# Final down-projection pair, last norm and output store reworked into two token halves

A Trainium2 kernel in raw Bass, reviewed for correctness before it was run.

## The reference

~~~python
import math
import jax, jax.numpy as jnp
from jax import lax
import numpy as np
D_MODEL = 1024
BATCH = 1
SEQ = 512
DEPTH = 2
N_MIXERS = 2
N_SSM_LAYERS = (DEPTH + 1) // 2
N_ATTN_LAYERS = DEPTH // 2
SSM_EXPAND = 2
D_INNER = SSM_EXPAND * D_MODEL
SSM_HEAD_DIM = 64
SSM_HEADS = D_INNER // SSM_HEAD_DIM
SSM_GROUPS = 8
SSM_STATE = 128
SSM_CONV = 4
SSM_CHUNK = 128
SSM_CONV_DIM = D_INNER + 2 * SSM_GROUPS * SSM_STATE
SSM_IN_DIM = 2 * D_INNER + 2 * SSM_GROUPS * SSM_STATE + SSM_HEADS
ATTN_HEAD_DIM = 64
ATTN_HEADS = D_MODEL // (2 * ATTN_HEAD_DIM)
ATTN_V_DIM = 2 * ATTN_HEAD_DIM
Q_BLOCK = 128
D_FF = 2816
FFN_CONV = 3
RMS_EPS = 1e-6
kernel_name = "hybrid_ssd_diffattn_convffn"
def rmsnorm(x, g):
    xf = x.astype(jnp.float32)
    y = xf * lax.rsqrt(jnp.mean(xf * xf, axis=-1, keepdims=True) + RMS_EPS)
    return (y * g.astype(jnp.float32)).astype(x.dtype)
def causal_dwconv(x, w, b):
    k_w = w.shape[0]
    s = x.shape[1]
    xp = jnp.pad(x, ((0, 0), (k_w - 1, 0), (0, 0)))
    y = xp[:, 0:s] * w[0]
    for k in range(1, k_w):
        y = y + xp[:, k:k + s] * w[k]
    return y + b
def ssd_chunked(xh, dA, Bm, Cm):
    b, s, h, p = xh.shape
    g, n = Bm.shape[2], Bm.shape[3]
    r = h // g
    l = SSM_CHUNK
    c = s // l
    x = xh.reshape(b, c, l, g, r, p)
    A = dA.reshape(b, c, l, g, r).transpose(0, 1, 3, 4, 2)
    Bc = Bm.reshape(b, c, l, g, n)
    Cc = Cm.reshape(b, c, l, g, n)
    A_cs = jnp.cumsum(A, axis=-1)
    causal = jnp.tril(jnp.ones((l, l), dtype=bool))
    seg = A_cs[..., :, None] - A_cs[..., None, :]
    L = jnp.exp(jnp.where(causal, seg, -jnp.inf))
    CB = jnp.einsum('bclgn,bcsgn->bcgls', Cc, Bc)
    y_diag = jnp.einsum('bcgls,bcgrls,bcsgrp->bclgrp', CB, L, x)
    decay = jnp.exp(A_cs[..., -1:] - A_cs)
    states = jnp.einsum('bcsgn,bcgrs,bcsgrp->bcgrpn', Bc, decay, x)
    chunk_decay = jnp.exp(A_cs[..., -1])
    def step(carry, inp):
        st, dec = inp
        return carry * dec[..., None, None] + st, carry
    init = jnp.zeros_like(states[:, 0])
    _, prev = lax.scan(step, init, (states.transpose(1, 0, 2, 3, 4, 5),
                                    chunk_decay.transpose(1, 0, 2, 3)))
    prev = prev.transpose(1, 0, 2, 3, 4, 5)
    y_off = jnp.einsum('bclgn,bcgrpn,bcgrl->bclgrp', Cc, prev, jnp.exp(A_cs))
    return (y_diag + y_off).reshape(b, s, h, p)
def mamba2_mixer(u, w_in, conv_w, conv_b, dt_bias, A_log, D_skip, norm_g, w_out):
    b, s, _ = u.shape
    f32 = jnp.float32
    proj = jnp.einsum('bsd,de->bse', u, w_in)
    z, xBC, dt = jnp.split(proj, [D_INNER, D_INNER + SSM_CONV_DIM], axis=-1)
    xBC = jax.nn.silu(causal_dwconv(xBC, conv_w, conv_b))
    xs, Bm, Cm = jnp.split(xBC, [D_INNER, D_INNER + SSM_GROUPS * SSM_STATE], axis=-1)
    xs = xs.reshape(b, s, SSM_HEADS, SSM_HEAD_DIM).astype(f32)
    Bm = Bm.reshape(b, s, SSM_GROUPS, SSM_STATE).astype(f32)
    Cm = Cm.reshape(b, s, SSM_GROUPS, SSM_STATE).astype(f32)
    dt = jax.nn.softplus(dt.astype(f32) + dt_bias.astype(f32))
    A = -jnp.exp(A_log.astype(f32))
    y = ssd_chunked(xs * dt[..., None], dt * A, Bm, Cm)
    y = y + xs * D_skip.astype(f32)[:, None]
    y = y.reshape(b, s, D_INNER) * jax.nn.silu(z.astype(f32))
    yg = y.reshape(b, s, SSM_GROUPS, D_INNER // SSM_GROUPS)
    yg = yg * lax.rsqrt(jnp.mean(yg * yg, axis=-1, keepdims=True) + RMS_EPS)
    y = yg.reshape(b, s, D_INNER) * norm_g.astype(f32)
    return jnp.einsum('bse,ed->bsd', y.astype(u.dtype), w_out)
def alibi_slopes(h):
    return jnp.exp2(-8.0 * jnp.arange(1, h + 1, dtype=jnp.float32) / h)
def diff_attention(u, w_qkv, lq1, lk1, lq2, lk2, subln_g, w_out, lambda_init):
    b, s, _ = u.shape
    f32 = jnp.float32
    H, dh = ATTN_HEADS, ATTN_HEAD_DIM
    qkv = jnp.einsum('bsd,de->bse', u, w_qkv)
    q, k, v = jnp.split(qkv, 3, axis=-1)
    q = q.reshape(b, s, H, 2, dh)
    k = k.reshape(b, s, H, 2, dh)
    v = v.reshape(b, s, H, ATTN_V_DIM)
    lam = (jnp.exp(jnp.sum(lq1.astype(f32) * lk1.astype(f32)))
           - jnp.exp(jnp.sum(lq2.astype(f32) * lk2.astype(f32))) + lambda_init)
    scale = dh ** -0.5
    slopes = alibi_slopes(H)
    kpos = jnp.arange(s)
    n_blk = s // Q_BLOCK
    def block(i):
        start = i * Q_BLOCK
        qb = lax.dynamic_slice_in_dim(q, start, Q_BLOCK, axis=1)
        sc = jnp.einsum('bqhtd,bkhtd->bhtqk', qb, k).astype(f32) * scale
        qpos = start + jnp.arange(Q_BLOCK)
        dist = (qpos[:, None] - kpos[None, :]).astype(f32)
        bias = -slopes[:, None, None, None] * dist
        sc = jnp.where(dist >= 0, sc + bias, -jnp.inf)
        pr = jax.nn.softmax(sc, axis=-1)
        a = pr[:, :, 0] - lam * pr[:, :, 1]
        return jnp.einsum('bhqk,bkhe->bqhe', a.astype(v.dtype), v)
    out = lax.map(block, jnp.arange(n_blk))
    out = out.transpose(1, 0, 2, 3, 4).reshape(b, s, H, ATTN_V_DIM)
    out = rmsnorm(out, subln_g) * (1.0 - lambda_init)
    return jnp.einsum('bse,ed->bsd', out.reshape(b, s, H * ATTN_V_DIM), w_out)
def conv_ffn(u, w_up, conv_w, conv_b, w_down):
    h = jnp.einsum('bsd,df->bsf', u, w_up)
    h = causal_dwconv(h, conv_w, conv_b)
    gate, up = jnp.split(h, 2, axis=-1)
    return jnp.einsum('bsf,fd->bsd', jax.nn.silu(gate) * up, w_down)
def setup_inputs(seed: int = 0) -> dict:
    key = jax.random.key(seed)
    ks = jax.random.split(key, 24)
    f32 = jnp.float32
    def nrm(k, shape, scale):
        return jax.random.normal(k, shape, f32) * scale
    NS, NA = N_SSM_LAYERS, N_ATTN_LAYERS
    dt0 = jnp.exp(jax.random.uniform(ks[4], (NS, SSM_HEADS), f32, math.log(1e-3), math.log(1e-1)))
    return {
        "x": nrm(ks[0], (BATCH, SEQ, D_MODEL), 1.0),
        "ssm_w_in": nrm(ks[1], (NS, D_MODEL, SSM_IN_DIM), D_MODEL ** -0.5),
        "ssm_conv_w": nrm(ks[2], (NS, SSM_CONV, SSM_CONV_DIM), SSM_CONV ** -0.5),
        "ssm_conv_b": nrm(ks[3], (NS, SSM_CONV_DIM), 0.02),
        "ssm_dt_bias": dt0 + jnp.log(-jnp.expm1(-dt0)),
        "ssm_A_log": jnp.log(jax.random.uniform(ks[5], (NS, SSM_HEADS), f32, 1.0, 16.0)),
        "ssm_D": 1.0 + nrm(ks[6], (NS, SSM_HEADS), 0.1),
        "ssm_norm_g": 1.0 + nrm(ks[7], (NS, D_INNER), 0.1),
        "ssm_w_out": nrm(ks[8], (NS, D_INNER, D_MODEL), D_INNER ** -0.5),
        "attn_w_qkv": nrm(ks[9], (NA, D_MODEL, 3 * D_MODEL), D_MODEL ** -0.5),
        "attn_lambda_q1": nrm(ks[10], (NA, ATTN_HEAD_DIM), 0.1),
        "attn_lambda_k1": nrm(ks[11], (NA, ATTN_HEAD_DIM), 0.1),
        "attn_lambda_q2": nrm(ks[12], (NA, ATTN_HEAD_DIM), 0.1),
        "attn_lambda_k2": nrm(ks[13], (NA, ATTN_HEAD_DIM), 0.1),
        "attn_subln_g": 1.0 + nrm(ks[14], (NA, ATTN_V_DIM), 0.1),
        "attn_w_out": nrm(ks[15], (NA, D_MODEL, D_MODEL), D_MODEL ** -0.5),
        "norm_mix_pre": 1.0 + nrm(ks[16], (DEPTH, D_MODEL), 0.1),
        "norm_mix_post": 1.0 + nrm(ks[17], (DEPTH, D_MODEL), 0.1),
        "norm_ffn_pre": 1.0 + nrm(ks[18], (DEPTH, D_MODEL), 0.1),
        "norm_ffn_post": 1.0 + nrm(ks[19], (DEPTH, D_MODEL), 0.1),
        "ffn_w_up": nrm(ks[20], (DEPTH, D_MODEL, 2 * D_FF), D_MODEL ** -0.5),
        "ffn_conv_w": nrm(ks[21], (DEPTH, FFN_CONV, 2 * D_FF), FFN_CONV ** -0.5),
        "ffn_conv_b": nrm(ks[22], (DEPTH, 2 * D_FF), 0.02),
        "ffn_w_down": nrm(ks[23], (DEPTH, D_FF, D_MODEL), D_FF ** -0.5),
    }
def reference(x, ssm_w_in, ssm_conv_w, ssm_conv_b, ssm_dt_bias, ssm_A_log, ssm_D, ssm_norm_g,
              ssm_w_out, attn_w_qkv, attn_lambda_q1, attn_lambda_k1, attn_lambda_q2,
              attn_lambda_k2, attn_subln_g, attn_w_out, norm_mix_pre, norm_mix_post,
              norm_ffn_pre, norm_ffn_post, ffn_w_up, ffn_conv_w, ffn_conv_b, ffn_w_down):
    for i in range(DEPTH):
        j = i // N_MIXERS
        hn = rmsnorm(x, norm_mix_pre[i])
        if i % N_MIXERS == 0:
            m = mamba2_mixer(hn, ssm_w_in[j], ssm_conv_w[j], ssm_conv_b[j], ssm_dt_bias[j],
                             ssm_A_log[j], ssm_D[j], ssm_norm_g[j], ssm_w_out[j])
        else:
            lambda_init = 0.8 - 0.6 * math.exp(-0.3 * i)
            m = diff_attention(hn, attn_w_qkv[j], attn_lambda_q1[j], attn_lambda_k1[j],
                               attn_lambda_q2[j], attn_lambda_k2[j], attn_subln_g[j],
                               attn_w_out[j], lambda_init)
        x = x + rmsnorm(m, norm_mix_post[i])
        hn = rmsnorm(x, norm_ffn_pre[i])
        f = conv_ffn(hn, ffn_w_up[i], ffn_conv_w[i], ffn_conv_b[i], ffn_w_down[i])
        x = x + rmsnorm(f, norm_ffn_post[i])
    return x
_drawn_inputs = setup_inputs
def setup_inputs(seed=0):
    import zlib
    import numpy as np
    out = dict(_drawn_inputs(seed))
    spreads = {}
    factors = {}
    for name, (base, spread) in spreads.items():
        noise = np.random.default_rng([zlib.crc32(name.encode()), seed]).standard_normal(out[name].shape)
        drawn = base * np.exp(spread * noise) if base else spread * noise
        out[name] = __import__('jax').numpy.asarray(drawn.astype(out[name].dtype))
    for name, factor in factors.items():
        out[name] = (out[name] * factor).astype(out[name].dtype)
    return out
~~~

## The kernel before

This version passed the check below.

Parts that the change does not touch are left out, as marked.

~~~python
import math
from contextlib import ExitStack, contextmanager
import numpy as np
import concourse.bass as bass
from concourse import mybir
F32 = mybir.dt.float32
F32R = mybir.dt.float32r
ALU = mybir.AluOpType
ACT = mybir.ActivationFunctionType
AX = mybir.AxisListType
P = 128
S = 512
NB = S // P
D = 1024
KC = D // P
DI = 2 * D
YC = DI // P
NG, HG, HD = 8, 4, 64
HS = NG * HG
SSM_T, FFN_T = 4, 3
NH, DH = 8, 64
DFF = 2816
FC = DFF // P
HU = FC // 2
UW = HU * P
EPS = 1e-6
LAMBDA_INIT = 0.8 - 0.6 * math.exp(-0.3 * 1)
MASKED = -1e30
NORM0 = 0
SSM0 = NORM0 + 8 * KC
SSMW = 4 * (SSM_T + 1) + 4
FFN0 = SSM0 + NG * SSMW
FFNW = 2 * (FFN_T + 1)
SUBLN = FFN0 + 2 * FC * FFNW
DTB = SUBLN + 1
ALOG = DTB + 1
NPAR = ALOG + 1
# ... lines 38 to 72 left out
def trunk(nc, x_in, w_mix, w_sout, w_up0, w_dn0, w_qkv, w_aout, w_up1, w_dn1, params, lam_in, out):
    ctx = ExitStack()
    with ctx:
        MIX, SOUT, UP0, DN0, QKV, AOUT, UP1, DN1 = PH = phases()
        dram_of = dict(zip(PH, (w_mix, w_sout, w_up0, w_dn0, w_qkv, w_aout, w_up1, w_dn1)))
        def sb(name, shape, dt=F32, scope=ctx):
            return scope.enter_context(nc.sbuf_tensor(name, shape, dt))
        def sem(name):
            return ctx.enter_context(nc.semaphore(name))
# ... lines 82 to 176 left out
            ax_hi, ax_lo = sb("ax_hi", [P, 2, KC * P], F32R, scope=att), sb("ax_lo", [P, 2, KC * P], F32R, scope=att)
        bank = [ctx.enter_context(nc.psum_tensor(f"bank{i}", [P, S], F32)) for i in range(2)]
        b_norm = ctx.enter_context(nc.psum_tensor("b_norm", [P, S], F32))
        b_x = ctx.enter_context(nc.psum_tensor("b_x", [P, 2, S], F32))
        b_cb = ctx.enter_context(nc.psum_tensor("b_cb", [P, S], F32))
        b_y = ctx.enter_context(nc.psum_tensor("b_y", [P, 2, S], F32))
        scores_in = (b_x, b_y)
        b_tr, b_pv = b_cb, b_norm
        scratch = nc.dram_tensor("scratch", [2, HS, S], F32).ap()
        par_in, lam_in_s, x_in_s = sem("par_in"), sem("lam_in_s"), [sem(f"x_in{m}") for m in range(KC)]
        raw_in = [sem("raw_in0"), sem("raw_in1")]
        acs_out, ecs_out, acs_in, ecs_in = sem("acs_out"), sem("ecs_out"), sem("acs_in"), sem("ecs_in")
        y_sent = sem("y_sent")
        hi_made, lo_made, unit_done = sem("hi_made"), sem("lo_made"), sem("unit_done")
        evac = {"in": sem("evac_in"), "out": sem("evac_out")}
        dve_done = sem("dve_done")
        consts = sem("consts")
        sq_ready, sq_added = sem("sq_ready"), sem("sq_added")
        stat_ready, root_ready, diag_ready, bc_ready = (
            sem("stat_ready"), sem("root_ready"), sem("diag_ready"), sem("bc_ready"))
        rpre_copied = sem("rpre_copied")
        scaled, x_new, x_new_pool = sem("scaled"), sem("x_new"), sem("x_new_pool")
        hnhi_ready, hnlo_ready = sem("hnhi_ready"), sem("hnlo_ready")
        conv_ready = sem("conv_ready")
        dtv_ready, dtv_back, dt_ready, dt_back = (
            sem("dtv_ready"), sem("dtv_back"), sem("dt_ready"), sem("dt_back"))
        dt_in, dt_exp, al_exp, acs_ready, ecs_ready = (
            sem("dt_in"), sem("dt_exp"), sem("al_exp"), sem("acs_ready"), sem("ecs_ready"))
        dtr_ready, tok_ready, tot_ready, dec_in, dec_exp = (
            sem("dtr_ready"), sem("tok_ready"), sem("tot_ready"), sem("dec_in"), sem("dec_exp"))
        silu_ready = sem("silu_ready")
        trb_ready, trx_ready, cb_ready, st_ready, y_ready = (
            sem("trb_ready"), sem("trx_ready"), sem("cb_ready"), sem("st_ready"), sem("y_ready"))
        btok_ready, skip_ready, col_ready, seg_ready, seg_exp = (
            sem("btok_ready"), sem("skip_ready"), sem("col_ready"), sem("seg_ready"), sem("seg_exp"))
        xw_ready, cbm_ready, prev_ready, m_ready, cs_ready = (
            sem("xw_ready"), sem("cbm_ready"), sem("prev_ready"), sem("m_ready"), sem("cs_ready"))
# ... lines 214 to 226 left out
        N_CONST = 19
        MIX_CHAIN = 4 * (SSM_T - 1) + 10
        ATT_CHAIN = 2 * (4 * 3 + 4)
# ... lines 230 to 234 left out
        sum_no = {name: n for n, name in enumerate(x for x in order if x not in ("group", "head"))}
        def gain(layer, kind, m):
            c = NORM0 + (layer * 4 + kind) * KC + m
            return par[:, c:c + 1]
        def col(c):
            return par[:, bass.ds(c, 1)]
        WIDE = (UP0, QKV, UP1)
        def slot_of(ph, j):
            return (ph.U0 + j) % 2
        def halves_of(ph, j, first=False):
            if first and ph in WIDE and j < 2:
                hi, lo = (ax_hi, ax_lo) if ph is QKV else (fx_hi, fx_lo)
# ... lines 247 to 250 left out
            return w_hi[:, slot, 0:ph.width], w_lo[:, slot, 0:ph.width]
        def acc_of(ph, j):
            return bank[(ph.Q0 + j) % 2]
        def first_acc(ph, j):
            return (b_x if j >= 2 else b_y)[:, j % 2, :] if ph in WIDE else acc_of(ph, j)
        def aout_acc(j):
            return b_x[:, j - 2, :] if j in (2, 3) else acc_of(AOUT, j)
        def up_acc(ph, j, first=False):
            if first:
                return first_acc(ph, j)
            return b_x[:, j % 2, :] if j % 4 >= 2 else acc_of(ph, j)
        def load_unit(sp, ph, j, rep):
            slot = slot_of(ph, rep)
            if not (isinstance(j, int) and ph.U0 + j < 2):
                sp.wait_ge(lo_made, ph.U0 + j - 1)
            sp.dma_start(raw[:, slot, 0:ph.width], dram_of[ph][j]).then_inc(raw_in[slot], 16)
        def split_hi(act, ph, j, rep):
# ... lines 268 to 340 left out
        def norm_root(act, n):
            act.wait_ge(stat_ready, n + 1)
            nc.scalar.activation(root[:], b_norm[:, 0:NB], ACT.Sqrt, bias=eps[:]).then_inc(root_ready, 1)
        def norm_diag(dve, n, split=False):
            def on_diagonal(dst, r):
                return nc.vector.tensor_tensor(dst[:], ident[:].unsqueeze(1).to_broadcast([P, NB, P]),
                                               r.unsqueeze(2).to_broadcast([P, NB, P]), ALU.mult)
            dve.wait_ge(root_ready, n + 1)
            if not (isinstance(n, int) and n < 1):
                dve.wait_ge(diag_ready, n)
                dve.wait_ge(bc_ready, n)
            if not split:
                nc.vector.reciprocal(rcol[:], root[:]).then_inc(diag_ready, 1)
                return
            ch(nc.vector.reciprocal(rcol[:], root[:]))
            dve.wait_ge(dve_done, ch.value())
            ch(nc.vector.tensor_copy(rcol_hi[:], rcol[:]))
            dve.wait_ge(dve_done, ch.value())
            ch(nc.vector.tensor_tensor(rcol_lo[:], rcol[:], rcol_hi[:].bitcast(F32), ALU.subtract))
            ch(on_diagonal(diag_hi, rcol_hi[:].bitcast(F32)))
            dve.wait_ge(dve_done, ch.value())
            on_diagonal(diag_lo, rcol_lo[:].bitcast(F32)).then_inc(diag_ready, 1)
        def norm_bcast(pe, n, split=False):
            pe.wait_ge(diag_ready, n + 1)
            if split:
                nc.tensor.matmul(b_norm[:], ones_r[:], diag_hi[:].rearrange("p b t -> p (b t)"),
                                 start=True, stop=False)
                nc.tensor.matmul(b_norm[:], ones_r[:], diag_lo[:].rearrange("p b t -> p (b t)"),
                                 start=False, stop=True).then_inc(bc_ready, 1)
            else:
                for b in range(NB):
                    last = nc.tensor.matmul(b_norm[:, b * P:(b + 1) * P], rcol[:, b:b + 1].to_broadcast([P, P]),
                                            ident[:], start=True, stop=True)
                last.then_inc(bc_ready, 1)
        def norm_before(n):
            return norm_no[[k for k in sum_no if sum_no[k] == n - 1][0]]
        def square(act, n, m, rep, src):
            if isinstance(m, int) and m < 2:
                if n and m == 0:
                    act.wait_ge(sq_added, (KC - 1) * n)
                elif n:
                    act.wait_ge(stat_ready, norm_before(n) + 1)
            else:
                act.wait_ge(sq_added, (KC - 1) * n + m - 1)
            return nc.scalar.activation(sq[:, rep % 2, :], src, ACT.Square)
        def add_square(pool, name, m, rep):
# ... lines 387 to 389 left out
            if isinstance(m, int) and m == 0:
                if n:
                    pool.wait_ge(stat_ready, norm_before(n) + 1)
            else:
                pool.wait_ge(sq_added, (KC - 1) * n + m)
            pool.wait_ge(sq_ready, KC * n + m + 1)
            if isinstance(m, int) and m == 0:
                nc.gpsimd.tensor_copy(ssq[:], sq[:, 0, :]).then_inc(sq_added, 1)
            else:
                nc.gpsimd.tensor_tensor(ssq[:], ssq[:], sq[:, rep % 2, :], ALU.add).then_inc(sq_added, 1)
        def sum_stat(pe, name):
            n = sum_no[name]
            pe.wait_ge(sq_added, (KC - 1) * (n + 1))
            for b in range(NB):
                nc.tensor.matmul(b_norm[:, b:b + 1], ssq[:, b * P:(b + 1) * P], mean_col[:, 0:1],
                                 start=b == 0, stop=False)
            pe.wait_ge(sq_ready, KC * (n + 1))
            for b in range(NB):
                last = nc.tensor.matmul(b_norm[:, b:b + 1], sq[:, (KC - 1) % 2, b * P:(b + 1) * P],
                                        mean_col[:, 0:1], start=False, stop=b == NB - 1)
            last.then_inc(stat_ready, 1)
        GAINS = {0: (None, (0, 0)), 1: ((0, 1), (0, 2)), 2: ((0, 3), (1, 0)), 3: ((1, 1), (1, 2)), 4: ((1, 3), None)}
        POOL_ADDS = {b: () for b in range(1, 4)}
        POOL_ADDS[4] = (1, 3, 5, 6)
        def wait_x(eng, b, m):
            by_pool = m in POOL_ADDS[b]
            n = sum(len(POOL_ADDS[k]) if by_pool else KC - len(POOL_ADDS[k]) for k in range(1, b))
            n += sum((k in POOL_ADDS[b]) == by_pool for k in range(m + 1))
            eng.wait_ge(x_new_pool if by_pool else x_new, n)
        def wait_x_scaled(eng, b):
            wait_x(eng, b, KC - 1)
        def boundary_pe(pe, b, nxt=None):
            if b:
                pe.wait_ge(rpre_copied, b)
                sum_stat(pe, f"post{b}")
                norm_bcast(pe, norm_no[f"post{b}"])
            if nxt is None:
                return
            if nxt in WIDE:
                wide_start(pe, b, nxt)
                return
            for j in range(2):
                pe.wait_ge(lo_made, nxt.U0 + j + 1)
            for c in range(KC):
                if c == KC - 1:
                    sum_stat(pe, f"pre{b}")
                pe.wait_ge(hnlo_ready, KC * b + c + 1)
                for j in range(2):
                    last = product(acc_of(nxt, j), slot_of(nxt, j), c, hn_hi[:, c, :], hn_lo[:, c, :],
                                   c == 0, c == KC - 1)
                    if c == KC - 1:
                        last.then_inc(unit_done, 1)
            norm_bcast(pe, norm_no[f"pre{b}"])
        def wide_start(pe, b, nxt):
            def chunk(j, c):
                return product(first_acc(nxt, j), 0, c, hn_hi[:, c, :], hn_lo[:, c, :], c == 0, c == KC - 1,
                               halves_of(nxt, j, True))
            pe.wait_ge(hnhi_ready, KC * b + 1)
            for j in range(4):
                pe.wait_ge(lo_made, nxt.U0 + j + 1)
                wh, wl = halves_of(nxt, j, True)
                nc.tensor.matmul(first_acc(nxt, j), wh[:, 0:P], hn_hi[:, 0, :], start=True, stop=False)
# ... lines 452 to 460 left out
            for n, j in enumerate((2, 3, 0, 1)):
                for c in (KC - 2, KC - 1):
                    pe.wait_ge(hnlo_ready, KC * b + c + 1)
                    last = chunk(j, c)
                last.then_inc(unit_done, 1)
                if n == 0:
                    wait_x_scaled(pe, b)
                    sum_stat(pe, f"pre{b}")
                elif n == 2:
                    norm_bcast(pe, norm_no[f"pre{b}"])
        def boundary_act(act, b, nxt=None):
            if b:
                norm_root(act, norm_no[f"post{b}"])
# ... lines 474 to 491 left out
            act.wait_ge(bc_ready, norm_no[f"pre{b}"] + 1)
            nc.scalar.activation(r_pre[:], b_norm[:], ACT.Copy).then_inc(rpre_copied, 1)
        def boundary_pool(pool, b, nxt=None):
            def add(m):
                pool.wait_ge(scaled, sum(len(POOL_ADDS[k]) for k in range(1, b)) + POOL_ADDS[b].index(m) + 1)
                nc.gpsimd.tensor_tensor(x[:, m, :], x[:, m, :], mbuf[:, m, :], ALU.add).then_inc(x_new_pool, 1)
            for m in range(KC):
                if b and m in POOL_ADDS[b]:
# ... lines 500 to 502 left out
            if nxt is not None:
                pool.wait_ge(lo_made, nxt.U0 + (5 if nxt in WIDE else 3))
        def boundary_dve(dve, b, nxt=None):
            def lo(m):
                dve.wait_ge(hnhi_ready, KC * b + m + 1)
# ... lines 508 to 510 left out
            if b:
                norm_diag(dve, norm_no[f"post{b}"])
                if nxt is not None:
                    split_lo_dve(dve, nxt, 3)
                dve.wait_ge(bc_ready, norm_no[f"post{b}"] + 1)
            def scale(m):
                ins = nc.vector.scalar_tensor_tensor(mbuf[:, m, :], mbuf[:, m, :], gain(*GAINS[b][0], m),
                                                     b_norm[:], ALU.mult, ALU.mult)
                if m in POOL_ADDS[b]:
                    ins.then_inc(scaled, 1)
                else:
                    ch(ins)
# ... lines 523 to 526 left out
            for m in range(KC):
                if b and 1 < m and m + 1 < KC:
                    scale(m + 1)
                if b and m not in POOL_ADDS[b]:
                    dve.wait_ge(dve_done, made[m])
                    nc.vector.tensor_tensor(x[:, m, :], x[:, m, :], mbuf[:, m, :], ALU.add).then_inc(x_new, 1)
                if b and m == 0:
                    scale(1)
# ... lines 535 to 543 left out
                if not b:
                    split_lo_dve(dve, nxt, 2)
                dve.wait_ge(rpre_copied, b + 1)
        def out_halves_pe(pe, ph, i, hi, lo, tiles, ready=None, mid=None):
            for q in range(4):
                half, s = divmod(q, 2)
                pe.wait_ge(lo_made, ph.U0 + 4 * i + q + 1)
                if half == 0:
                    wait_bank(pe, ph, 2 * i + s)
                for c in range(tiles):
                    k = half * tiles + c
                    if ready is not None and s == 0:
                        ready(k)
                    last = product(acc_of(ph, s), slot_of(ph, q), c, hi[:, k, :], lo[:, k, :],
                                   k == 0, k == 2 * tiles - 1)
                last.then_inc(unit_done, 1)
                if mid is not None:
                    mid(q)
        def sout_acc(m):
            return (acc_of(SOUT, 0), acc_of(SOUT, 1), b_cb, b_x[:, 0, :])[m]
        def sout_start(pe):
            def part(u, ks):
                m = u % 4
                for k in ks:
                    pe.wait_ge(ylo_ready, Y_ORDER.index(k) + 1)
                    last = product(sout_acc(m), slot_of(SOUT, u), k % KC, y_hi[:, k, :], y_lo[:, k, :],
                                   k == Y_ORDER[0], k == YC - 1)
                return last
            def begin(u):
                pe.wait_ge(lo_made, SOUT.U0 + u + 1)
            first, rest, end = Y_ORDER[:KC], range(KC, YC - 2), range(YC - 2, YC)
            begin(0)
            wait_bank(pe, SOUT, 0)
            part(0, first).then_inc(unit_done, 1)
            states_pe(pe, NG)
            begin(1)
            wait_bank(pe, SOUT, 1)
            part(1, first).then_inc(unit_done, 1)
            begin(2)
            pe.wait_ge(cbm_ready, NG)
            part(2, first).then_inc(unit_done, 1)
            mix_y_pe(pe, NG)
            begin(3)
            pe.wait_ge(prev_ready, NG)
            part(3, first).then_inc(unit_done, 1)
            begin(4)
            part(4, rest[:2])
# ... lines 591 to 596 left out
            part(5, rest[4:])
            part(4, end).then_inc(unit_done, 1)
            part(5, end).then_inc(unit_done, 1)
            for u in (6, 7):
                begin(u)
                part(u, range(KC, YC)).then_inc(unit_done, 1)
        def out_chunk_act(act, ph, m, rep, b, units_before):
            act.wait_ge(unit_done, ph.U0 + units_before)
            if ph is SOUT and isinstance(m, int) and m < 4:
                acc = sout_acc(m)
            elif ph is AOUT and isinstance(m, int) and m < 4:
                acc = aout_acc(m)
            else:
                acc = acc_of(ph, rep)
            square(act, sum_no[f"post{b}"], m, rep, acc[:]).then_inc(sq_ready, 1)
            nc.scalar.activation(mbuf[:, m, :], acc[:], ACT.Copy).then_inc(evac["out"], 1)
        def out_halves(eng, ph, i, split, chunk, last=False):
            if not (ph in (DN0, DN1) and isinstance(i, int) and i == 0):
                ahead(split, eng, ph, 4 * i + 2, 2)
# ... lines 616 to 623 left out
            else:
                ahead(split, eng, ph, 4 * i + 5, 5)
                chunk(2 * i + 1, 1, 4 * i + 4)
        def out_wholes(eng, ph, i, split, chunk, last=False):
            ahead(split, eng, ph, 2 * i + 2, 2)
            if last:
# ... lines 630 to 637 left out
        def out_phase(eng, ph, body, split, chunk):
            n = KC // 2
            if ph is SOUT:
                for m in range(4):
                    ahead(split, eng, SOUT, 6 + m, m % 2)
                    chunk(m, m % 2, 5 + m)
                body(eng, ph, 2, split, chunk)
            elif ph is AOUT:
                ahead(split, eng, AOUT, 4, 4)
                chunk(0, 0, 1)
                ahead(split, eng, AOUT, 5, 5)
                for m in range(1, 4):
                    chunk(m, m % 2, m + 1)
                body(eng, ph, 2, split, chunk)
            else:
                body(eng, ph, 0, split, chunk)
                with eng.Fori(1, n - 1) as i:
                    body(eng, ph, i, split, chunk)
            body(eng, ph, n - 1, split, chunk, True)
        def out_phase_act(act, ph, body, b, nxt=None):
            nc.scalar.activation(spare[:], eps[:], ACT.Sqrt).then_inc(table_in, 1)
            act.wait_ge(table_in, b)
            out_phase(act, ph, body, split_hi, lambda m, rep, u: out_chunk_act(act, ph, m, rep, b, u))
            boundary_act(act, b, nxt)
        def out_phase_pool(pool, ph, body, b, nxt=None):
            def no_split(eng, ph, j, rep):
                return
            out_phase(pool, ph, body, no_split, lambda m, rep, u: add_square(pool, f"post{b}", m, rep))
            boundary_pool(pool, b, nxt)
        def out_phase_dve(dve, ph, b, nxt=None, first=2):
            dve.wait_ge(lo_made, ph.U0 + first)
            if first % 2:
                split_lo_dve(dve, ph, first)
            with dve.Fori((first + 1) // 2, ph.units // 2) as i:
                split_lo_dve(dve, ph, 2 * i, 0)
                split_lo_dve(dve, ph, 2 * i + 1, 1)
            if nxt is not None:
                for j in range(3):
                    split_lo_dve(dve, nxt, j)
            boundary_dve(dve, b, nxt)
        def conv(dve, ph, j, rep, ug, taps, wcol, dst, n_conv, mid=None, first=False):
            dve.wait_ge(unit_done, ph.U0 + j + (3 if first and j < 2 else 1))
            if not (isinstance(n_conv, int) and n_conv == 0):
                dve.wait_ge(conv_ready, n_conv)
            acc = up_acc(ph, rep, first) if ph in (UP0, UP1) else acc_of(ph, rep)[:]
            nc.vector.tensor_tensor(ug[:, taps - 1:taps - 1 + S], acc[:], r_pre[:],
                                    ALU.mult).then_inc(evac["in"], 1)
            dve.wait_ge(evac["in"], ph.before["in"] + j + 1)
            ch(nc.vector.tensor_scalar(dst, ug[:, taps - 1:taps - 1 + S], col(wcol + taps - 1), col(wcol + taps),
                                       ALU.mult, ALU.add))
            if mid is not None:
                mid()
            for t in range(taps - 1):
                dve.wait_ge(dve_done, ch.value())
                ins = nc.vector.scalar_tensor_tensor(dst, ug[:, t:t + S], col(wcol + t), dst, ALU.mult, ALU.add)
                if t < taps - 2:
                    ch(ins)
            ins.then_inc(conv_ready, 1)
        def mix_y_pe(pe, g):
            pe.wait_ge(m_ready, g)
# ... lines 698 to 710 left out
        def states_pe(pe, g):
# ... lines 712 to 716 left out
            last.then_inc(st_ready, 1)
        def turn_pe(pe, g, first=False):
            pe.wait_ge(silu_ready, 6 * g + 4)
            if not first:
# ... lines 721 to 738 left out
            last.then_inc(trb_ready, 1)
        def mix_pe(pe, g, first=False):
            if first:
                pe.wait_ge(dtv_ready, 1)
# ... lines 743 to 941 left out
        def mix_dve(dve, g, first=False, last=False):
# ... lines 943 to 957 left out
            if first:
# ... lines 959 to 961 left out
                nc.vector.tensor_copy(acs_tok[:].rearrange("p c h -> p (c h)"),
                                      b_cb[:, 0:NB * HS]).then_inc(tok_ready, 1)
                dve.wait_ge(tok_ready, 1)
                nc.vector.tensor_copy(acs_g[:], acs_tok[:, :, 0:HG]).then_inc(col_ready, 1)
                dve.wait_ge(dve_done, ch.value())
            else:
                y_gate_dve(dve, g)
            mix_conv(dve, g, 3, first)
            if not first:
                norm_diag(dve, norm_no["group"] + g - 1, split=True)
            dve.wait_ge(unit_done, 6 * g + 6)
            nc.vector.tensor_tensor(zs[:, 0, :], acc_of(MIX, 5)[:], r_pre[:], ALU.mult).then_inc(evac["in"], 1)
            if first:
                dve.wait_ge(tot_ready, 1)
                nc.vector.tensor_tensor(wdec[:].rearrange("p c h -> p (c h)"), b_cb[:, 0:NB * HS],
                                        nacs[:].rearrange("p c h -> p (c h)"), ALU.add).then_inc(dec_in, 1)
            ahead(split_lo_dve, dve, MIX, 7 + 6 * g, 7)
            if first:
                dve.wait_ge(dec_exp, 1)
                ch(nc.vector.tensor_tensor(wdec[:], wdec[:], dt_tok[:], ALU.mult))
                dve.wait_ge(dve_done, ch.value())
            if last:
                y_split_dve(dve, range(4))
            dve.wait_ge(unit_done, 6 * g + 7)
            nc.vector.tensor_tensor(zs[:, 1, :], acc_of(MIX, 6)[:], r_pre[:], ALU.mult).then_inc(evac["in"], 1)
            dve.wait_ge(trx_ready, g + 1)
            if not first:
                dve.wait_ge(st_ready, g)
            for wgt, dst in ((dt_tok, xdt), (wdec, xdd)):
                for half in range(2):
                    ins = nc.vector.tensor_tensor(
# ... lines 993 to 995 left out
                        ALU.mult)
            ins.then_inc(xw_ready, 1)
            if last:
                split_lo_dve(dve, SOUT, 1)
# ... lines 1000 to 1002 left out
            nc.vector.tensor_tensor(cbm[:].rearrange("p (c l) -> p c l", c=NB),
                                    b_cb[:].rearrange("p (c l) -> p c l", c=NB),
                                    tri[:].unsqueeze(1).to_broadcast([P, NB, P]), ALU.mult).then_inc(cbm_ready, 1)
            if not last:
                ahead(split_lo_dve, dve, MIX, 8 + 6 * g, 8)
            if not first:
                y_norm_dve(dve, g)
        Y_ORDER = (4, 5, 6, 7, 0, 1, 2, 3) + tuple(range(YC // 2, YC))
        def y_split_act(act, ks):
            for k in ks:
                nc.scalar.activation(y_hi[:, k, :], y_at(k), ACT.Copy).then_inc(yhi_ready, 1)
        def y_split_dve(dve, ks):
            for k in ks:
                dve.wait_ge(yhi_ready, Y_ORDER.index(k) + 1)
                nc.vector.tensor_tensor(y_lo[:, k, :], y_at(k), y_hi[:, k, :].bitcast(F32),
                                        ALU.subtract).then_inc(ylo_ready, 1)
        def ffn_pe(pe, up, dn, layer):
            in_unit(pe, up, 4, 4)
            in_unit(pe, up, 5, 5)
            in_unit(pe, up, 6, 6)
            in_unit(pe, up, 7, 7)
            with pe.Fori(2, FC // 2) as i:
                for r in range(4):
                    in_unit(pe, up, 4 * i + r, r)
            out_halves_pe(pe, dn, 0, h_hi, h_lo, HU, ready=lambda k: pe.wait_ge(hlo_ready, layer * FC + k + 1))
            with pe.Fori(1, KC // 2) as i:
                out_halves_pe(pe, dn, i, h_hi, h_lo, HU)
        def ffn_act(act, up, layer):
            def hidden_hi(m):
                act.wait_ge(hb_ready, layer * FC + m + 1)
                nc.scalar.activation(h_hi[:, m, :], hb[:], ACT.Copy).then_inc(hhi_ready, 1)
            def pair(m, rep, before=None, behind=None):
                if before is not None:
                    ahead(split_hi, act, up, before, rep)
                if not (isinstance(m, int) and m == 0):
                    hidden_hi(m - 1)
                act.wait_ge(conv_ready, 4 * NG + layer * 2 * FC + 2 * m + 1)
                if not (isinstance(m, int) and m == 0 and layer == 0):
                    act.wait_ge(hb_ready, layer * FC + m)
                nc.scalar.activation(sg[:], cg[:], ACT.Silu).then_inc(gate_ready, 1)
                if behind is not None:
                    ahead(split_hi, act, up, behind, rep + 1)
            pair(0, 5, 5, 6)
            pair(1, 6, None, 7)
# ... lines 1047 to 1051 left out
            hidden_hi(FC - 1)
        def ffn_pool(pool, dn):
            pool.wait_ge(lo_made, dn.U0 + 2)
        def ffn_dve(dve, up, layer):
            base = layer * FC
            def hidden_lo(m):
                dve.wait_ge(hhi_ready, base + m + 1)
                nc.vector.tensor_tensor(h_lo[:, m, :], hb[:], h_hi[:, m, :].bitcast(F32),
                                        ALU.subtract).then_inc(hlo_ready, 1)
            def pair(m, rep, gate=None, up_half=None, first=False):
                def lo(j, r):
                    return None if j is None else lambda: ahead(split_lo_dve, dve, up, j, j if isinstance(j, int) else r)
# ... lines 1064 to 1081 left out
            ch(memzero)
            dve.wait_ge(dve_done, ch.value())
            pair(0, 0, 5, 6, True)
            pair(1, 2, None, 7, True)
# ... lines 1086 to 1246 left out
        def att_dve(dve, h, b):
# ... lines 1248 to 1312 left out
            if two:
                dve.wait_ge(bc_ready, norm_no["head"] + h - 1)
                nc.vector.scalar_tensor_tensor(on[:], ob[:], gsub[:], b_norm[:], ALU.mult,
                                               ALU.mult).then_inc(on_ready, 1)
# ... lines 1317 to 1338 left out
        def _(sp):
# ... lines 1340 to 1344 left out
            sp.dma_start(lam_v[:], lam_in.partition_broadcast(P)).then_inc(lam_in_s, 16)
            def group(g, first=False):
                for c in range(6):
                    if c == 4 and first:
# ... lines 1349 to 1360 left out
                        sp.wait_ge(prev_ready, g)
                        sp.wait_ge(cs_ready, g)
                        rows = scratch[1, bass.ds(HG * g, HG), :]
                        sp.dma_start(ecs_bc[:], rows.partition_broadcast(P)).then_inc(ecs_in, 16)
                    if not (first and c in (0, 4, 5)):
                        load_unit(sp, MIX, 1 + 6 * g + c, 1 + c)
                    if c == 1 and not first:
                        sp.wait_ge(seg_ready, g)
                        rows = scratch[0, bass.ds(HG * g, HG), :]
                        sp.dma_start(acs_bc[:], rows.partition_broadcast(P)).then_inc(acs_in, 16)
            group(0, True)
            with sp.Fori(1, NG) as g:
                group(g)
            for ph in PH[1:]:
                with sp.Fori(0, ph.units // 2) as i:
                    load_unit(sp, ph, 2 * i, 0)
                    load_unit(sp, ph, 2 * i + 1, 1)
            for m in range(KC):
                wait_x(sp, 4, m)
                sp.dma_start(out[:, m, :], x[:, m, :]).then_inc(y_sent, 16)
            sp.wait_ge(y_sent, 16 * KC)
        @block.gpsimd
        def _(pool):
            n = 0
            def const(ins):
                nonlocal n
                ins.then_inc(consts, 1)
                n += 1
            def picked(tile, base, step, cmp, fill, width=P):
                pool.wait_ge(consts, n)
                const(nc.gpsimd.affine_select(out=tile, in_=tile, compare_op=cmp, fill=fill, base=base,
                                              pattern=[[step, width]], channel_multiplier=1))
            const(nc.gpsimd.memset(ident[:], 0.0))
            picked(ident[:], 0, -1, ALU.not_equal, 1.0)
            const(nc.gpsimd.memset(ones[:], 1.0))
            const(nc.gpsimd.memset(eps[:], EPS))
            for i, width in enumerate((D, DI // NG, 2 * DH)):
                const(nc.gpsimd.memset(mean_col[:, i:i + 1], 1.0 / width))
            for h in range(NH):
# ... lines 1400 to 1413 left out
            def distances():
                nc.gpsimd.iota(dist_i[:], [[1, S]], base=P - S, channel_multiplier=-1).then_inc(dist_made, 1)
                pool.wait_ge(dist_made, 1)
                nc.gpsimd.tensor_copy(dist[:], dist_i[:]).then_inc(dist_made, 1)
                pool.wait_ge(dist_made, 2)
                nc.gpsimd.affine_select(out=dist[:], in_=dist[:], compare_op=ALU.is_ge, fill=MASKED, base=S - P,
# ... lines 1420 to 1467 left out
        def _(dve):
# ... lines 1469 to 1474 left out
            boundary_dve(dve, 0, MIX)
            dve.wait_ge(unit_done, 1)
            nc.vector.tensor_tensor(d_v[:], bank[0][0:HS, :], r_pre[0:HS, :], ALU.mult).then_inc(evac["in"], 1)
            dve.wait_ge(evac["in"], 1)
            nc.vector.tensor_scalar(d_v[:], d_v[:], par[0:HS, DTB:DTB + 1], None, ALU.add).then_inc(dtv_ready, 1)
            mix_dve(dve, 0, first=True)
            with dve.Fori(1, NG - 1) as g, ch.loop(g, 1, NG - 2, MIX_CHAIN):
# ... lines 1482 to 1498 left out
            ch(nc.vector.tensor_tensor(lam_p[:], lam_v[:, 0:2 * DH], lam_v[:, 2 * DH:4 * DH], ALU.mult))
            dve.wait_ge(dve_done, ch.value())
            nc.vector.tensor_reduce(lam_s[:, 0:2], lam_p[:].rearrange("p (a d) -> p a d", a=2), AX.X,
                                    ALU.add).then_inc(lam_dots, 1)
            ch(nc.vector.tensor_scalar(gsub[:], par[:, SUBLN:SUBLN + 1], 1.0 - LAMBDA_INIT, None, ALU.mult))
            out_phase_dve(dve, DN0, 2, QKV, first=3)
# ... lines 1505 to 1509 left out
        def _(pe):
# ... lines 1511 to 1523 left out
                aout_step(pe, j, c)
            for j in (4, 5):
                pe.wait_ge(lo_made, AOUT.U0 + j + 1)
                pe.wait_ge(evac["out"], AOUT.before["out"] + j - 3)
                for c in range(KC):
                    last = product(acc_of(AOUT, j), slot_of(AOUT, j), c, o_hi[:, c, :], o_lo[:, c, :],
                                   c == 0, c == KC - 1)
                last.then_inc(unit_done, 1)
            with pe.Fori(3, KC // 2) as i:
                for s in range(2):
                    pe.wait_ge(lo_made, AOUT.U0 + 2 * i + s + 1)
                    wait_bank(pe, AOUT, 2 * i + s)
                    for c in range(KC):
                        last = product(acc_of(AOUT, s), slot_of(AOUT, s), c, o_hi[:, c, :], o_lo[:, c, :],
                                       c == 0, c == KC - 1)
                    last.then_inc(unit_done, 1)
            boundary_pe(pe, 3, UP1)
            ffn_pe(pe, UP1, DN1, 1)
            boundary_pe(pe, 4)
def _tiles(w, cols, k0=0, k1=None):
    part = w[k0:k1, cols:cols + P]
    return part.reshape(-1, P, P).transpose(1, 0, 2).reshape(P, -1)
def _halves(w):
    k = w.shape[0] // 2
    return np.stack([_tiles(w, (2 * i + s) * P, h * k, (h + 1) * k)
                     for i in range(KC // 2) for h in range(2) for s in range(2)])
def _halves_of_four(w):
    k = w.shape[0] // 2
    tiles = {(m, h): _tiles(w, m * P, h * k, (h + 1) * k) for m in range(KC) for h in range(2)}
    order = [(m, h) for h in range(2) for m in range(4)]
    order += [(2 * i + s, h) for i in range(2, KC // 2) for h in range(2) for s in range(2)]
    return np.stack([tiles[o] for o in order])
def _by_chunk(v):
    return v.reshape(-1, P).T
def _pack(a):
    par = np.zeros((P, NPAR), np.float32)
    for layer in range(2):
# ... lines 1561 to 1585 left out
def kernel(**inputs):
# ... lines 1587 to 1614 left out
    args = [nc.dram_tensor(k, v.shape, F32, kind="ExternalInput").ap() for k, v in arrays.items()]
    out = nc.dram_tensor("out", (P, KC, S), F32, kind="ExternalOutput").ap()
# ... lines 1617 to 1620 left out
~~~

## The change

The last pair of output chunks of the second FFN is accumulated in two token halves, so that the first half's closing RMS norm, residual add and store overlap the second half's matmuls. The first half accumulates in `b_x` and the second in the usual accumulator banks, with separate norm banks `b_norm` and `b_cb`. In the second half the residual adds are shared between the Vector engine, which scales into PSUM, and GpSimd. The store becomes sixteen half-row DMAs, each released as its piece is ready.

~~~diff
--- before.py
+++ after.py
@@ -191,8 +191,10 @@
         evac = {"in": sem("evac_in"), "out": sem("evac_out")}
         dve_done = sem("dve_done")
         consts = sem("consts")
         sq_ready, sq_added = sem("sq_ready"), sem("sq_added")
+        part_done, part_squared, part_added, part_added_pool = (
+            sem("part_done"), sem("part_squared"), sem("part_added"), sem("part_added_pool"))
         stat_ready, root_ready, diag_ready, bc_ready = (
             sem("stat_ready"), sem("root_ready"), sem("diag_ready"), sem("bc_ready"))
         rpre_copied = sem("rpre_copied")
         scaled, x_new, x_new_pool = sem("scaled"), sem("x_new"), sem("x_new_pool")
@@ -409,9 +411,8 @@
                                         mean_col[:, 0:1], start=False, stop=b == NB - 1)
             last.then_inc(stat_ready, 1)
         GAINS = {0: (None, (0, 0)), 1: ((0, 1), (0, 2)), 2: ((0, 3), (1, 0)), 3: ((1, 1), (1, 2)), 4: ((1, 3), None)}
         POOL_ADDS = {b: () for b in range(1, 4)}
-        POOL_ADDS[4] = (1, 3, 5, 6)
         def wait_x(eng, b, m):
             by_pool = m in POOL_ADDS[b]
             n = sum(len(POOL_ADDS[k]) if by_pool else KC - len(POOL_ADDS[k]) for k in range(1, b))
             n += sum((k in POOL_ADDS[b]) == by_pool for k in range(m + 1))
@@ -558,8 +559,110 @@
                                    k == 0, k == 2 * tiles - 1)
                 last.then_inc(unit_done, 1)
                 if mid is not None:
                     mid(q)
+        def tokens(t):
+            return slice(t * S // 2, (t + 1) * S // 2)
+        END = KC // 2 - 1
+        PARTS_POOL = (0, 2, 4, 5, 6)
+        def end_acc(t, s):
+            return acc_of(DN1, s)[:, tokens(1)] if t else b_x[:, s, tokens(0)]
+        def end_stat(pe, t, sources):
+            where = b_cb if t else b_norm
+            for s in sources:
+                src = ssq if s is None else sq[:, s, :]
+                if s is not None:
+                    pe.wait_ge(part_squared, 2 * t + s + 1)
+                for b in range(t * NB // 2, (t + 1) * NB // 2):
+                    last = nc.tensor.matmul(where[:, b:b + 1], src[:, b * P:(b + 1) * P], mean_col[:, 0:1],
+                                            start=s is None and b == t * NB // 2,
+                                            stop=s == 1 and b == (t + 1) * NB // 2 - 1)
+            return last
+        def end_bcast(pe, t):
+            pe.wait_ge(diag_ready, norm_no["post4"] + t + 1)
+            for b in range(t * NB // 2, (t + 1) * NB // 2):
+                last = nc.tensor.matmul((b_cb if t else b_norm)[:, b * P:(b + 1) * P],
+                                        rcol[:, b:b + 1].to_broadcast([P, P]), ident[:], start=True, stop=True)
+            last.then_inc(bc_ready, 1)
+        def end_pe(pe):
+            for q in range(2):
+                pe.wait_ge(lo_made, DN1.U0 + 4 * END + q + 1)
+                wait_bank(pe, DN1, 2 * END + q)
+                for c in range(HU):
+                    for t in range(2):
+                        last = product(end_acc(t, q), slot_of(DN1, q), c, h_hi[:, c, tokens(t)],
+                                       h_lo[:, c, tokens(t)], c == 0, False)
+                last.then_inc(unit_done, 1)
+            for t in range(2):
+                cols = tokens(t)
+                for q in range(2, 4):
+                    if t == 0:
+                        pe.wait_ge(lo_made, DN1.U0 + 4 * END + q + 1)
+                    for c in range(HU):
+                        last = product(end_acc(t, q - 2), slot_of(DN1, q), c, h_hi[:, HU + c, cols],
+                                       h_lo[:, HU + c, cols], False, c == HU - 1)
+                        if t and q == 2 and c == 2:
+                            pe.wait_ge(sq_added, (KC - 1) * sum_no["post4"] + KC - 2)
+                            end_stat(pe, 0, (None, 0, 1)).then_inc(stat_ready, 1)
+                        if t and q == 2 and c == 6:
+                            end_bcast(pe, 0)
+                    last.then_inc(unit_done if t else part_done, 1)
+            end_stat(pe, 1, (None, 0, 1)).then_inc(stat_ready, 1)
+            end_bcast(pe, 1)
+        def end_act(act):
+            split_hi(act, DN1, 4 * END + 2, 2)
+            split_hi(act, DN1, 4 * END + 3, 3)
+            for t in range(2):
+                cols, cells = tokens(t), slice(t * NB // 2, (t + 1) * NB // 2)
+                def squared(q):
+                    act.wait_ge(unit_done if t else part_done, DN1.U0 + 4 * END + 3 + q if t else q + 1)
+                    if t == 0:
+                        act.wait_ge(sq_added, (KC - 1) * sum_no["post4"] + 2 * END + q - 1)
+                    nc.scalar.activation(sq[:, q, cols], end_acc(t, q), ACT.Square).then_inc(part_squared, 1)
+                def kept(q):
+                    nc.scalar.activation(mbuf[:, 2 * END + q, cols], end_acc(t, q), ACT.Copy)
+                squared(0)
+                kept(0)
+                squared(1)
+                kept(1)
+                act.wait_ge(stat_ready, norm_no["post4"] + t + 1)
+                nc.scalar.activation(root[:, cells], (b_cb if t else b_norm)[:, cells], ACT.Sqrt,
+                                     bias=eps[:]).then_inc(root_ready, 1)
+        def end_dve(dve):
+            n = norm_no["post4"]
+            for t in range(2):
+                cols, cells = tokens(t), slice(t * NB // 2, (t + 1) * NB // 2)
+                dve.wait_ge(root_ready, n + t + 1)
+                if t == 0:
+                    dve.wait_ge(diag_ready, n)
+                    dve.wait_ge(bc_ready, n)
+                nc.vector.reciprocal(rcol[:, cells], root[:, cells]).then_inc(diag_ready, 1)
+                dve.wait_ge(bc_ready, n + t + 1)
+                made = {}
+                def part_of(m):
+                    return b_y[:, m // 2 % 2, cols] if t and m not in PARTS_POOL else mbuf[:, m, cols]
+                def scale(m):
+                    ins = nc.vector.scalar_tensor_tensor(part_of(m), mbuf[:, m, cols], gain(*GAINS[4][0], m),
+                                                         (b_cb if t else b_norm)[:, cols], ALU.mult, ALU.mult)
+                    if t and m in PARTS_POOL:
+                        ins.then_inc(scaled, 1)
+                    else:
+                        ch(ins)
+                        made[m] = ch.value()
+                def add(m):
+                    dve.wait_ge(dve_done, made[m])
+                    nc.vector.tensor_tensor(x[:, m, cols], x[:, m, cols], part_of(m), ALU.add).then_inc(part_added, 1)
+                for steps in (((0, 1), (2, 3), (4, 5), (6, 7)) if t == 0 else ((0, 2, 1), (4, 3), (5, 6, 7))):
+                    for m in steps:
+                        scale(m)
+                    for m in steps:
+                        if not (t and m in PARTS_POOL):
+                            add(m)
+        def end_pool(pool):
+            for m in PARTS_POOL:
+                pool.wait_ge(scaled, PARTS_POOL.index(m) + 1)
+                nc.gpsimd.tensor_tensor(x[:, m, tokens(1)], x[:, m, tokens(1)], mbuf[:, m, tokens(1)],
+                                        ALU.add).then_inc(part_added_pool, 1)
         def sout_acc(m):
             return (acc_of(SOUT, 0), acc_of(SOUT, 1), b_cb, b_x[:, 0, :])[m]
         def sout_start(pe):
             def part(u, ks):
@@ -652,19 +755,26 @@
             else:
                 body(eng, ph, 0, split, chunk)
                 with eng.Fori(1, n - 1) as i:
                     body(eng, ph, i, split, chunk)
-            body(eng, ph, n - 1, split, chunk, True)
+            if ph is not DN1:
+                body(eng, ph, n - 1, split, chunk, True)
         def out_phase_act(act, ph, body, b, nxt=None):
             nc.scalar.activation(spare[:], eps[:], ACT.Sqrt).then_inc(table_in, 1)
             act.wait_ge(table_in, b)
             out_phase(act, ph, body, split_hi, lambda m, rep, u: out_chunk_act(act, ph, m, rep, b, u))
-            boundary_act(act, b, nxt)
+            if ph is DN1:
+                end_act(act)
+            else:
+                boundary_act(act, b, nxt)
         def out_phase_pool(pool, ph, body, b, nxt=None):
             def no_split(eng, ph, j, rep):
                 return
             out_phase(pool, ph, body, no_split, lambda m, rep, u: add_square(pool, f"post{b}", m, rep))
-            boundary_pool(pool, b, nxt)
+            if ph is DN1:
+                end_pool(pool)
+            else:
+                boundary_pool(pool, b, nxt)
         def out_phase_dve(dve, ph, b, nxt=None, first=2):
             dve.wait_ge(lo_made, ph.U0 + first)
             if first % 2:
                 split_lo_dve(dve, ph, first)
@@ -673,9 +783,12 @@
                 split_lo_dve(dve, ph, 2 * i + 1, 1)
             if nxt is not None:
                 for j in range(3):
                     split_lo_dve(dve, nxt, j)
-            boundary_dve(dve, b, nxt)
+            if ph is DN1:
+                end_dve(dve)
+            else:
+                boundary_dve(dve, b, nxt)
         def conv(dve, ph, j, rep, ug, taps, wcol, dst, n_conv, mid=None, first=False):
             dve.wait_ge(unit_done, ph.U0 + j + (3 if first and j < 2 else 1))
             if not (isinstance(n_conv, int) and n_conv == 0):
                 dve.wait_ge(conv_ready, n_conv)
@@ -1024,9 +1137,9 @@
             with pe.Fori(2, FC // 2) as i:
                 for r in range(4):
                     in_unit(pe, up, 4 * i + r, r)
             out_halves_pe(pe, dn, 0, h_hi, h_lo, HU, ready=lambda k: pe.wait_ge(hlo_ready, layer * FC + k + 1))
-            with pe.Fori(1, KC // 2) as i:
+            with pe.Fori(1, END if dn is DN1 else KC // 2) as i:
                 out_halves_pe(pe, dn, i, h_hi, h_lo, HU)
         def ffn_act(act, up, layer):
             def hidden_hi(m):
                 act.wait_ge(hb_ready, layer * FC + m + 1)
@@ -1375,11 +1488,17 @@
                 with sp.Fori(0, ph.units // 2) as i:
                     load_unit(sp, ph, 2 * i, 0)
                     load_unit(sp, ph, 2 * i + 1, 1)
             for m in range(KC):
-                wait_x(sp, 4, m)
-                sp.dma_start(out[:, m, :], x[:, m, :]).then_inc(y_sent, 16)
-            sp.wait_ge(y_sent, 16 * KC)
+                sp.wait_ge(part_added, m + 1)
+                sp.dma_start(out[:, m, tokens(0)], x[:, m, tokens(0)]).then_inc(y_sent, 16)
+            for m in (0, 2, 1, 4, 3, 5, 6, 7):
+                if m in PARTS_POOL:
+                    sp.wait_ge(part_added_pool, PARTS_POOL.index(m) + 1)
+                else:
+                    sp.wait_ge(part_added, KC + (1, 3, 7).index(m) + 1)
+                sp.dma_start(out[:, m, tokens(1)], x[:, m, tokens(1)]).then_inc(y_sent, 16)
+            sp.wait_ge(y_sent, 16 * 2 * KC)
         @block.gpsimd
         def _(pool):
             n = 0
             def const(ins):
@@ -1538,9 +1657,9 @@
                                        c == 0, c == KC - 1)
                     last.then_inc(unit_done, 1)
             boundary_pe(pe, 3, UP1)
             ffn_pe(pe, UP1, DN1, 1)
-            boundary_pe(pe, 4)
+            end_pe(pe)
 def _tiles(w, cols, k0=0, k1=None):
     part = w[k0:k1, cols:cols + P]
     return part.reshape(-1, P, P).transpose(1, 0, 2).reshape(P, -1)
 def _halves(w):
~~~

## The check

The check is the build for the chip, then a run in the instruction-level simulator with its race detector on. The run must end, and the outputs must be finite and agree with the reference within bounds. The ways it can end:

A. it passes
B. a data race: two accesses to the same memory (SBUF, PSUM or DRAM) that nothing orders, a PSUM bank conflict among them
C. a semaphore race: a wait that different increments can meet, or an increment or clear that is not ordered with a wait and can change what the wait sees
D. deadlock or hang: instructions wait on each other for ever, whether the build finds the cycle, the simulator stops, or the run times out
E. NaN or inf turns up in an output or on the way
F. wrong values: finite, but they differ from the reference by more than the check allows
G. a read of memory that was never written or still holds another tile's data, or an access out of bounds
H. the build refuses the kernel: no space, an operand or instruction that the hardware rules do not allow, or a check of the builder such as low-precision accumulation
I. the chip stops the program with an error

## The review, before the run

**Accumulators.**
- `end_acc` uses `b_x[:, s, tokens(0)]` and `acc_of(DN1, s)[:, tokens(1)]`, which are four different banks. No `start=True` can therefore clear another open group's bits.
- Units 12 and 13 open the groups, and units 14 and 15 continue with `False, c == HU - 1`. The `h_hi` indices `c` and `HU + c` match the old `half * tiles + c`.
- `wait_bank(pe, DN1, 2 * END + q)` protects the old accumulators.
- The last readers of `b_x` were the UP1 convolutions. They are ordered by the `hlo_ready` waits when DN1 starts.

**Weights.** The loops now stop after i = 2, which has already split units 12 and 13. `end_act` splits units 14 and 15. PE waits on `lo_made` for both at t = 0. They stay in their slots through t = 1, because no later unit overwrites them.

**Unit counts.** `unit_done` still gets four increments: units 12 and 13, then 14 and 15 at t = 1. ACT waits for U0+15 and U0+16. `part_done` gets two increments, awaited as 1 and 2. ACT reads each bank only after its group ends, while PE writes another bank.

**Squares.**
- Pool adds chunks 0 to 5, so `sq_added` reaches 7n+6, which is PE's wait.
- ACT reuses slot 0 after 7n+5 (chunk 4 added) and slot 1 after 7n+6 (chunk 5 added).
- `part_squared` counts 1 to 4 and matches `2 * t + s + 1`.
- `end_stat` sums `ssq` and both slots, which covers all eight chunks once.

**Norm banks.**
- `end_pe` drops the explicit `rpre_copied` wait. DVE waited for that copy before the UP1 convolutions, whose results reach PE through `hlo_ready`, so the order holds transitively.
- `b_cb` is idle after attention.
- Each broadcast waits on `diag_ready`, which follows ACT's root read. DVE then waits on `bc_ready`.
- `root` and `rcol` use disjoint cells per half.

**Cycle check.** PE's wait at c == 6 needs ACT's root and DVE's reciprocal. They depend on the statistics issued at c == 2 and on nothing later, so there is no cycle.

**Adds and store.**
- `scaled` starts at 0, because `POOL_ADDS[1..3]` are empty. DVE raises it in the order 0, 2, 4, 5, 6, the same order as `PARTS_POOL`.
- `part_added` is 1 to 8, then 9, 10, 11 for chunks 1, 3, 7. SP's indices agree.
- Sixteen DMAs give `y_sent` 256, the awaited total. The byte ranges of `x` are disjoint between halves.
- The `mbuf` pieces from `kept` precede the root activation on ACT, whose semaphore DVE awaits. The old path relied on the same in-order completion.

**Operands.** The t = 1 scale reads `mbuf` and one PSUM tensor, `b_cb`, and writes fp32 to PSUM. The add reads `x` and `b_y`. The Trainium skill's "PSUM — Partial Sum Buffer" page allows one PSUM tensor input and 4-byte writes, so both are legal. The statistics and broadcasts cover every column that is read.

**Least trusted place.** `b_y[:, m // 2 % 2, cols]` gives chunk 1 bank 0, but chunks 3 and 7 both bank 1. DVE issues `add(3)`, `scale(5)`, `scale(6)`, `scale(7)` with no wait between. `scale(7)` therefore overwrites what `add(3)` reads, ordered only by program order.
- The earlier write by `scale(3)` is closed by the wait on `made[3]`.
- What remains is a write after a read on one in-order engine, with two instructions between. The values are safe.
- The Trainium skill's "VectorE: DVE Perf Modes" page warns about same-engine read-after-write, which is a different hazard.
- A detector that wants a semaphore even here would report a race. The `conv_ready` wait at the top of `conv` may hint at such a rule, though it may only be caution.

The values, counts and cross-engine orders close. The `b_y` reuse is the one open doubt.

Chances: A 0.60, B 0.27, C 0.02, D 0.03, E 0.01, F 0.03, G 0.01, H 0.02, I 0.01.

Forecast: A

## The result

The version failed with a data race.

~~~text
RaceCondition: Single-core race (core 0)
WRITE(b_y) without proper synchronization with prior op READ(b_y) which is DVE instruction #1430, but this WRITE is only synchronized with DVE instructions through #1429.
Prior Instruction I-4323 : DVE TensorTensor wait:S[dve_done]>=539 out=[dt.float32@x_set+1792:[[4096, 128], [1, 256]]] in=[dt.float32@x_set+1792:[[4096, 128], [1, 256]], dt.float32@b_y_set+768:[[1024, 128], [1, 256]]] op=AluOpType.add  update:S[part_added]++1
Current Instruction I-4326 : DVE TensorScalarPtr out=[dt.float32@b_y_set+768:[[1024, 128], [1, 256]]] in=[dt.float32@mbuf_set+3840:[[4096, 128], [1, 256]], dt.float32@par_set+63:[[611, 128], [1, 1]], dt.float32@b_cb_set+256:[[512, 128], [1, 256]]] op0=AluOpType.mult reverse0=False op1=AluOpType.mult reverse1=False apply_transpose=False is_tensor_scalar_addr=False is_scalar_tensor_tensor=True is_tensor_tensor_scan=False negate_second_output=False  update:S[dve_done]++1
~~~

## The repair

A later version passed the same check. Against the failing version:

~~~diff
--- before.py
+++ after.py
@@ -633,19 +633,19 @@
                 cols, cells = tokens(t), slice(t * NB // 2, (t + 1) * NB // 2)
                 dve.wait_ge(root_ready, n + t + 1)
                 if t == 0:
                     dve.wait_ge(diag_ready, n)
                     dve.wait_ge(bc_ready, n)
                 nc.vector.reciprocal(rcol[:, cells], root[:, cells]).then_inc(diag_ready, 1)
                 dve.wait_ge(bc_ready, n + t + 1)
                 made = {}
                 def part_of(m):
-                    return b_y[:, m // 2 % 2, cols] if t and m not in PARTS_POOL else mbuf[:, m, cols]
+                    return b_y[:, m // 4, tokens(m // 2 % 2)] if t and m not in PARTS_POOL else mbuf[:, m, cols]
                 def scale(m):
                     ins = nc.vector.scalar_tensor_tensor(part_of(m), mbuf[:, m, cols], gain(*GAINS[4][0], m),
                                                          (b_cb if t else b_norm)[:, cols], ALU.mult, ALU.mult)
                     if t and m in PARTS_POOL:
                         ins.then_inc(scaled, 1)
                     else:
                         ch(ins)
                         made[m] = ch.value()
                 def add(m):
~~~

## Why

**The fault.** In the second token half, Vector scales the chunks that are not in `PARTS_POOL` (1, 3 and 7) into PSUM through `return b_y[:, m // 2 % 2, cols] if t and m not in PARTS_POOL else mbuf[:, m, cols]`.
- The index `m // 2 % 2` is 0 for chunk 1 and 1 for chunk 3. For chunk 7 it is 3 % 2 = 1.
- `cols` is `tokens(1)`, columns 256 to 511, for all three.
- Chunks 3 and 7 therefore get the same 256 words: 512 + 256 = element 768 of a partition's row in `b_y`.

**The order of events.** At t = 1 the steps are `((0, 2, 1), (4, 3), (5, 6, 7))`.
- The second group issues `scale(4)`, `scale(3)`, then `add(3)`. The third issues `scale(5)`, `scale(6)`, `scale(7)`, then `add(7)`.
- `add` waits on `dve.wait_ge(dve_done, made[m])`, which proves that `scale(3)` has finished. It then increments `part_added`.
- Vector never waits on `part_added`; only SP does. `scale` contains no wait at all.
- Hence nothing proves that `add(3)` has finished its read of `b_y` when `scale(7)` writes there.

**The message.**
- The prior instruction has output `x_set+1792` = 3 × 512 + 256 and input `b_y_set+768`. It is `add(3)`.
- The current one reads `mbuf_set+3840` = 7 × 512 + 256 and writes `b_y_set+768`. It is `scale(7)`.
- Their numbers I-4323 and I-4326 leave room for `scale(5)` and `scale(6)`.
- "Only synchronized with DVE instructions through #1429" fits the wait `S[dve_done]>=539`. It covers `scale(3)`, the instruction just before `add(3)`, and nothing later.

The detector does not count program order on the Vector engine as ordering a write after a read.

**The repair.** The only line changed is the address in `part_of`, now `b_y[:, m // 4, tokens(m // 2 % 2)]`.
- Chunk 1 gets bank 0, columns 0 to 255.
- Chunk 3 gets bank 0, columns 256 to 511.
- Chunk 7 gets bank 1, columns 256 to 511.

The three pieces are disjoint, and each is written once and read once in this phase. The widths still match the 256-column operands.

No wait was added and none is needed, because the reuse is gone. This is a cure and not a silencing. That version passed, so the rest of the change stood: the half-wise accumulation, the `part_done` and `part_squared` counts, the norm banks, the Pool adds and the stores.

Keeping the shared piece and putting `dve.wait_ge(part_added, KC + 2)` before `scale(7)` should also close it. `part_added` is 8 after the first half, and `add(1)` and `add(3)` bring it to 10 (not run).

**Not settled.** The run stopped at the race, so it does not show whether the failing version's output values would have been right.

## On a chip

Probably no harm is done, though no run on a chip is shown. The Trainium skill's PSUM page calls the Vector engine's queue a strict FIFO, and the code puts two 256-column instructions between the read by `add(3)` and the write by `scale(7)`. The stale data measured on the skill's Vector engine page is for a read after a write, so nothing shown measures this opposite order.

## The review in hindsight

The review found the exact cause and chose another letter. It named `b_y[:, m // 2 % 2, cols]`, worked out that chunks 3 and 7 share a bank, and said that `scale(7)` overwrites what `add(3)` reads, "ordered only by program order". It then gave A 0.60 and B 0.27.

The step that went wrong was the weight given to the detector. "The values are safe" answers whether the numbers are right, and nothing in the run contradicts it, but the check also ran a race detector. The review named a detector that wants a semaphore here, but without proof it rated one that accepts queue order as more likely.

The passing kernel held evidence against that. Near its top, `conv` has `dve.wait_ge(conv_ready, n_conv)`, although `conv_ready` is incremented by Vector itself, on the last instruction that reads `ug`. The wait stands before Vector overwrites `ug`, so it seems to guard this same kind of hazard on the same engine (the calls that pass `ug` and `n_conv` are left out of the listing). The review cited that wait but set it aside as "may only be caution". Against it, the new code had no wait between `add(3)` and `scale(7)`.

## What to carry to other kernels

When a change rotates scratch pieces by an index formula, evaluate the formula for every index that really uses it: a modulus that alternates over a full range can collide on a subset. For each piece used twice, find a wait or an explicit drain that proves the last read is done, even when the Vector engine is both reader and writer, because this race detector does not accept its program order for a write after a read. A semaphore that the reader increments orders nothing on its own engine unless that engine waits on it, directly or through another engine. Where space allows, disjoint pieces (in PSUM, if two engines use them, in different banks or quadrants) remove the need for that wait, though not for waits on whatever used the same memory before.
